# A change to a kernel

A Trainium2 kernel in Tile. Each change is traced through the code before it is run; then its result is given, and at the end why.

## The inputs

From the reference program:

~~~python
D_MODEL = 1024
BATCH = 1
SEQ = 512
DEPTH = 1
CTX_LEN = 256
GRID_W = 64
D_MIX = D_MODEL
D_ATTN = D_MIX // 2
D_CONV = D_MIX - D_ATTN
HEAD_DIM = 64
N_Q_HEADS = D_ATTN // HEAD_DIM
N_KV_HEADS = 2
GROUP = N_Q_HEADS // N_KV_HEADS
ROPE_AXIS_DIM = HEAD_DIM // 2
ROPE_THETA = 10000.0
Q_BLOCK = 128
CONV_WIDTH = 31
CONV_PAD = (CONV_WIDTH - 1) // 2
EPS = 1e-6
Q_LO, Q_HI = 0, D_ATTN
K_LO, K_HI = Q_HI, Q_HI + N_KV_HEADS * HEAD_DIM
V_LO, V_HI = K_HI, K_HI + N_KV_HEADS * HEAD_DIM
ZA_LO, ZA_HI = V_HI, V_HI + D_ATTN
GLU_LO, GLU_HI = ZA_HI, ZA_HI + 2 * D_CONV
ZC_LO, ZC_HI = GLU_HI, GLU_HI + D_CONV
D_IN = ZC_HI
DEPTH_2 = 2
BLOCK_Q = 128
LN_EPS = 1e-5
N_SB_HEADS = D_MODEL // (2 * HEAD_DIM)
N_DSA_HEADS = D_MODEL // (2 * HEAD_DIM)
N_IDX_HEADS = 4
IDX_DIM = 64
DSA_TOPK_MAX = 256
N_DIFF_HEADS = D_MODEL // (2 * HEAD_DIM)
DIFF_DIM = HEAD_DIM
D_FF = ((-(-8 * D_MODEL // 3)) + 255) // 256 * 256
SB_W = N_SB_HEADS * HEAD_DIM
DSA_W = N_DSA_HEADS * HEAD_DIM
def setup_inputs(seed=0):
    out = dict(first_inputs(seed))
    for name, value in second_inputs(seed + 1).items():
        if name != "x":
            out[name + "_2"] = value
    return out
def setup_inputs(seed=0):
    import zlib
    import numpy as np
    out = dict(_drawn_inputs(seed))
    spreads = {}
    factors = {'ctx': 3.462,
     'b_mod': 3.222,
     'norm_w': 3.027,
     'q_norm_w': 8.0,
     'k_norm_w': 8.0,
     'conv_b': 7.337,
     'conv_ln_w': 4.039,
     'conv_ln_b': 8.0,
     'b_pw': 6.151,
     'b_mod_2': 3.605,
     'lam_q1_2': 5.914,
     'lam_k1_2': 4.616,
     'lam_q2_2': 4.326,
     'lam_k2_2': 8.0,
     'subln_g_2': 23.225}
    for name, (base, spread) in spreads.items():
        noise = np.random.default_rng([zlib.crc32(name.encode()), seed]).standard_normal(out[name].shape)
        drawn = base * np.exp(spread * noise) if base else spread * noise
        out[name] = jnp.asarray(drawn.astype(out[name].dtype))
    for name, factor in factors.items():
        out[name] = (out[name] * factor).astype(out[name].dtype)
    return out
~~~

## The kernel

This version passes the check below. Parts that the changes do not touch are left out, as marked.

~~~python
import math
import numpy as np
import concourse.bacc as bacc
import concourse.bass as bass
import concourse.tile as tile
from concourse import mybir
from concourse.bass_utils import run_bass_kernel_spmd
F = mybir.dt.float32
R = mybir.dt.float32r
BF = mybir.dt.bfloat16
I32 = mybir.dt.int32
AF = mybir.ActivationFunctionType
OP = mybir.AluOpType
AX = mybir.AxisListType.X
PSUM = bass.MemoryType.PSUM
P = 128
T = 512
D = 1024
KT = D // P
CTX = 256
DFF = 2816
FT = DFF // P
CW = 31
# ... lines 24 to 27 left out
VECS = {}
# ... lines 29 to 42 left out
class Kern:
# ... lines 44 to 46 left out
        self.fill = []
    def nm(self, s):
        self.n += 1
        return f"{s}_{self.n}"
    def t(self, tag, bufs, name, dt=F, shape=(P, T)):
        return self.ph.tile(list(shape), dt, tag=tag, bufs=bufs, name=self.nm(name))
    def L(self, name):
        return self.lnp.tile([P, 256], F, tag="l", name=self.nm(name))
    def H(self, name):
        return self.hp.tile([P, T], R, tag="h", name=self.nm(name))
    def S(self, name, n=8):
        return self.sml.tile([P, n], F, tag="S", name=self.nm(name))
    def C(self, name, shape, dt=F):
        return self.cst.tile(list(shape), dt, tag=name, name=name)
    def pg(self, name="g"):
        return self.psg.tile([P, T], F, tag="g", name=self.nm(name))
    def ps(self, name="s"):
        w, n = self.pcfg["s"]
        return self.pph.tile([P, w * T], F, tag="s", bufs=n, name=self.nm(name))
    def pt(self, name="t"):
        return self.pph.tile([P, T], F, tag="t", bufs=self.pcfg["t"], name=self.nm(name))
    def pm(self, name="m"):
        return self.pph.tile([P, T], F, tag="m", bufs=self.pcfg["m"], name=self.nm(name))
    def vec(self, name, i=0, n=1):
        o, _ = VECS[name]
        return self.v[:, o + i:o + i + n]
    def low(self, n=4000):
        return self.tc.high_priority(-n)
    def boost(self, n=3000):
        return self.tc.high_priority(n)
    def tick(self, n=1):
        for _ in range(n):
            if self.fill:
                self.fill.pop(0)()
    def mm(self, out, lhsT, rhs, start, stop):
        self.nc.tensor.matmul(out, lhsT, rhs, start=start, stop=stop, skip_group_check=True)
    def hi(self, out, src, eng="act"):
        if eng == "act":
            self.nc.scalar.copy(out, src)
        else:
            self.nc.vector.tensor_copy(out, src)
    def lo(self, out, src, hi, eng="dve"):
        e = self.nc.vector if eng == "dve" else self.nc.gpsimd
        e.tensor_sub(out, src, hi.bitcast(F))
    def tt(self, out, a, b, op, eng="dve"):
        e = self.nc.vector if eng == "dve" else self.nc.gpsimd
        e.tensor_tensor(out, a, b, op)
    def stt(self, out, a, s, b, op0, op1):
        self.nc.vector.scalar_tensor_tensor(out, a, s, b, op0=op0, op1=op1)
    def ts(self, out, a, s1, s2=None, op0=OP.mult, op1=None, eng="dve"):
        e = self.nc.vector if eng == "dve" else self.nc.gpsimd
        if op1 is None:
            e.tensor_scalar(out, a, s1, None, op0=op0)
        else:
            e.tensor_scalar(out, a, s1, s2, op0=op0, op1=op1)
    def act_(self, out, a, f, bias=0.0, scale=1.0, accum=None):
        kw = {} if accum is None else {"accum_out": accum}
        self.last = self.nc.scalar.activation(out, a, f, bias=bias, scale=scale, **kw)
        return self.last
    def exp_ln_tables(self):
        with self.tc.issue_after(self.last.ins):
            self.nc.scalar.preload_act_table_set("natural_log_exp_and_others")
    def dump(self, name, ap):
        if self.dbg is not None and name in self.dbg:
            self.nc.sync.dma_start(self.dbg[name], ap)
    def load_w(self, src, nel, eh="act", el="pool"):
        raw = self.wraw.tile([P, 1024], F, tag="wr", name=self.nm("wr"))
        self.nc.sync.dma_start(raw[:, :nel], src)
        wh = self.whl.tile([P, 1024], R, tag="wh", name=self.nm("wh"))
# ... lines 116 to 120 left out
    def gemm(self, out, w, xs, sl, start=True, stop=True):
        wh, wl = w
        nk = len(xs)
        for i, (xh, xl) in enumerate(xs):
            a = slice(i * P, (i + 1) * P)
            self.mm(out, wh[:, a], xh[:, sl], start and i == 0, False)
            self.mm(out, wh[:, a], xl[:, sl], False, False)
            self.mm(out, wl[:, a], xh[:, sl], False, stop and i == nk - 1)
    def gemm_full(self, src, xs, sl, name="g", eh="act", el="pool"):
# ... lines 130 to 138 left out
    def gemm_v(self, src, xs, name, put):
        ws = [self.load_w(src[kh], 1024) for kh in range(2)]
        for tp in range(2):
# ... lines 142 to 154 left out
            with self.boost():
                put(tp, p)
            self.tick()
    def setup(self):
        nc, d = self.nc, self.d
        self.v = self.C("vec", [P, NVEC])
        nc.sync.dma_start(self.v, d["vec"])
        self.ident = self.C("ident", [P, P])
        nc.sync.dma_start(self.ident, d["ident"])
        self.identb = self.C("identb", [P, P], BF)
# ... lines 165 to 170 stand in the diff
        nc.vector.memset(self.blk[64:128, 64:128], 1.0)
        self.eps6 = self.C("eps6", [P, 1])
        nc.vector.memset(self.eps6, 1e-6)
        self.eps5 = self.C("eps5", [P, 1])
        nc.vector.memset(self.eps5, 1e-5)
        self.halfpi = self.C("halfpi", [P, 1])
        nc.vector.memset(self.halfpi, math.pi / 2)
        self.sgn = self.C("sgn", [P, 1])
        nc.sync.dma_start(self.sgn, d["sgn"])
    def masks(self):
        nc, d = self.nc, self.d
        tri = self.t("cv", 4, "tri", F, [P, 3 * P])
        nc.sync.dma_start(tri, d["tri"])
        self.m_qk = self.C("m_qk", [P, P], BF)
        nc.vector.tensor_copy(self.m_qk, tri[:, 0:P])
        self.m_kq = self.C("m_kq", [P, P], BF)
        nc.vector.tensor_copy(self.m_kq, tri[:, P:2 * P])
        self.ntri = self.C("ntri", [P, P], R)
        nc.vector.tensor_copy(self.ntri, tri[:, 2 * P:3 * P])
        self.nones = self.C("nones", [P, P], R)
# ... lines 191 to 197 stand in the diff
        nc.vector.tensor_copy(ang, pi)
        self.ts(ang, ang, self.vec("inv"))
        k = tm("k")
        magic = 1.5 * 2.0 ** 23
        self.ts(k, ang, 1.0 / TWO_PI, magic, OP.mult, OP.add)
        self.ts(k, k, -magic, None, OP.add)
# ... lines 204 to 206 left out
        for q in (a, b, c):
            self.stt(ang, k, -q, ang, OP.mult, OP.add)
        lim = 3.1415925
        self.ts(ang, ang, -lim, lim, OP.max, OP.min)
        self.c2 = self.C("rope2c", [P, T])
        self.s2 = self.C("rope2s", [P, T])
        sn = tm("sn")
        self.act_(sn, ang, AF.Sin)
# ... lines 215 to 248 stand in the diff
                for b in range(2):
                    c = (2 * hf + b) * P
                    nc.tensor.transpose(q[:, c:c + rows], sb[:rows, b * P:(b + 1) * P], self.ident[:rows, :rows])
            qv = q.rearrange("p (b r) -> p b r", b=4)
            for i, oi in enumerate(out):
                o = oi.rearrange("p (j b) -> p j b", b=4)
                bb = bias.rearrange("p (j b) -> p j b", b=4)
# ... lines 256 to 267 stand in the diff
            rounds.append(st + [plus])
        o = {n: m[:, i:i + 8] for n, i in (("sh_m", 0), ("sc_m", 8), ("g_m", 16), ("sh_f", 24), ("sc_f", 32), ("g_f", 40))}
        return rounds, o
    def rstd(self, out, src, eps, scale, t, newton=True):
        epst = {1e-6: self.eps6, 1e-5: self.eps5}[eps]
        self.act_(t, src, AF.Ln, bias=epst, scale=scale)
        self.act_(out, t, AF.Exp, scale=-0.5)
        if newton:
            self.stt(t, out, -0.5 * scale, out, OP.mult, OP.mult)
            self.stt(t, src, eps / scale, t, OP.add, OP.mult)
            self.stt(out, t, 1.5, out, OP.add, OP.mult)
    def block1(self, x):
# ... lines 280 to 341 stand in the diff
        bpw2 = self.C("bpw2", [P, 4])
# ... lines 343 to 352 stand in the diff
            self.stt(rs[:, :n], p, wcol, rs[:, :n], OP.mult, OP.mult)
            return rs
        KX = [[self.t("kv", 9, "kxh", R), self.t("kv", 9, "kxl", R)] for j in range(2)]
        KC = [self.t("kv", 9, "kc", R) for j in range(2)]
        KC = [[t[:, 0:CTX], t[:, CTX:T]] for t in KC]
        V = [self.t("kv", 9, "V", R) for j in range(3)]
        def vslot(i, j):
            return V[i // 2][:, (i % 2) * 256 + j * 128:(i % 2) * 256 + (j + 1) * 128]
        def put_kv(kn, n, dst):
            for j in range(2):
                a = slice(64 * j, 64 * j + 64)
# ... lines 364 to 366 left out
                self.hi(kh[o], kn[a, :n], "dve")
                self.lo(kl[a], kn[a, :n], kh[a], "dve")
                self.lo(kl[o], kn[a, :n], kh[a], "dve")
        def put_v(p, n, i0):
            vs = gt("vs")
            self.act_(vs[:, :n], p, AF.Copy, scale=0.5)
            t = self.pt("vt")
            for i in range(n // P):
                nc.tensor.transpose(t[:, i * P:(i + 1) * P], vs[:, i * P:(i + 1) * P], self.ident)
            for i in range(n // P):
                dst = V[(i0 + i) // 2][:, ((i0 + i) % 2) * 256:((i0 + i) % 2 + 1) * 256].rearrange("p (j h e) -> p j h e", j=2, h=2)
# ... lines 378 to 383 stand in the diff
        put_kv(head_norm(p[:, :CTX], self.vec("k_norm_w"), CTX), CTX, KC)
        p = self.pg("kx")
        self.gemm(p, wk, u, ALL)
        kr = head_norm(p, self.vec("k_norm_w"), T)
        self.rope(kr, self.c1, self.s1, kr, gt)
        put_kv(kr, T, KX)
        wv = self.load_w(W[5], 1024)
        p = self.pg("vc")
        self.gemm(p[:, :CTX], wv, uc, slice(0, CTX))
        put_v(p[:, :CTX], CTX, 4)
# ... lines 394 to 514 stand in the diff
        self.tt(out, src, c, OP.mult, "pool")
        self.tt(sh, sh, s, OP.mult, "dve")
        self.tt(out, out, sh, OP.add, "pool")
    def rope_psum(self, p, scale, tm):
        out = tm("rp")
        with self.boost():
            self.act_(out, p, AF.Copy, scale=scale)
        self.rope(out, self.c2, self.s2, out, tm)
        return out
    def split_stack(self, src, bufs):
        t1, t2 = self.t("qst", bufs, "qa", R), self.t("qst", bufs, "qb", R)
        self.hi(t1[0:64], src[0:64], "act")
        self.hi(t2[64:128], src[64:128], "act")
        self.lo(t1[64:128], src[0:64], t1[0:64], "dve")
        self.lo(t2[0:64], src[64:128], t2[64:128], "dve")
        return t1, t2
    def softmax(self, s, e, n):
        nc = self.nc
        m = self.S("m")
        nc.vector.tensor_reduce(m[:, 0:1], s, axis=AX, op=OP.max, negate=True)
        self.act_(e[:, :n], s, AF.Exp, bias=m[:, 0:1], accum=m[:, 1:2])
        nc.vector.reciprocal(m[:, 2:3], m[:, 1:2])
        self.ts(e[:, :n], e[:, :n], m[:, 2:3], 1.0, OP.mult, OP.mult, "pool")
        return e
    def head_out(self, o, hh, oh, ol, zs=None):
        nc = self.nc
        a = slice(64 * hh, 64 * hh + 64)
        f = self.t("o", 2, "of")
        b = slice(64 - 64 * hh, 128 - 64 * hh)
        nc.scalar.copy(f[b], o[64:128])
        self.tt(f[a], o[0:64], f[b], OP.add)
        if zs is not None:
# ... lines 547 to 583 stand in the diff
        self.tt(c, b, sc, OP.mult)
        self.tt(c, c, sh, OP.add)
        return a, c
    def even(self, h):
        nc, d = self.nc, self.d
        ALL = slice(0, T)
        W = d["w_even"]
        gt = lambda n, dt=F: self.t("gt", 5, n, dt)
        kk = self.rope_psum(self.gemm_full(W[12], h, ALL, "kk"), 1.0, gt)
        KD = [self.t("kd", 5, "kdh", R), self.t("kd", 5, "kdl", R)]
# ... lines 594 to 617 left out
        for qt in range(1, 4):
            n = (qt + 1) * P
            acc = self.t("sc", 3, "sc")
            for hh in range(4):
                s = self.ps("ix")
                qs = qi[hh][:, qt * P:(qt + 1) * P]
# ... lines 624 to 640 left out
        cat = [None] * 8
# ... lines 642 to 776 left out
    def odd(self, h):
        nc, d = self.nc, self.d
        ALL = slice(0, T)
        W = d["w_odd"]
        gt = lambda n, dt=F: self.t("gt", 5, n, dt)
# ... lines 782 to 792 left out
        sg = self.C("sg", [P, 1])
        self.ts(sg, self.vec("subln_g"), 1.0 - lam_init)
        cat = []
        def vdf(c):
            VV = [[self.t("vv", 8, "vh", R), self.t("vv", 8, "vl", R)] for _ in range(2)]
# ... lines 798 to 811 left out
        def attend(hd, qk, VV):
            qh, ql, kh_, kl_ = qk
            ar = []
            for qt in range(4):
                n = (qt + 1) * P
                qs = slice(qt * P, (qt + 1) * P)
                s2 = self.ps("sd")
# ... lines 819 to 835 left out
            pts = []
            for kt in range(4):
# ... lines 838 to 840 left out
                ph, pl = self.t("pt", 8, "ph", R), self.t("pt", 8, "pl", R)
# ... lines 842 to 853 left out
            sq = self.t("o", 3, "osq")
# ... lines 855 to 857 left out
            rs = self.t("o", 3, "ors")
            self.rstd(rs, pss, 1e-5, 1.0 / P, sq, newton=False)
            self.stt(rs, o, sg, rs, OP.mult, OP.mult)
            oh, ol = self.t("cat", 16, "cath", R), self.t("cat", 16, "catl", R)
# ... lines 862 to 864 left out
        VV = vdf(0)
        qk = qkp(0)
        for hd in range(8):
            V0, q0 = VV, qk
            attend(hd, q0, V0)
            if hd % 2 == 1 and hd < 7:
                VV = vdf((hd + 1) // 2)
            if hd < 7:
                qk = qkp(hd + 1)
        return cat
# ... lines 875 to 889 stand in the diff
        ALL = slice(0, T)
        a = []
        for m in range(FT):
            pg = self.gemm_full(d["w_gu"][l][2 * m], h, ALL, "fg")
            pu = self.gemm_full(d["w_gu"][l][2 * m + 1], h, ALL, "fu")
            s = self.t("fs", 2, "fs")
            silu = self.act_(s, pg, AF.Silu)
            self.tt(s, pu, s, OP.mult)
            ah, al = self.t("a", 44, "ah", R), self.t("a", 44, "al", R)
            self.hi(ah, s, "act")
# ... lines 900 to 905 left out
    def build(self, out):
        nc, tc, d = self.nc, self.tc, self.d
        from contextlib import ExitStack, contextmanager
        with ExitStack() as es:
# ... lines 910 to 916 left out
            self.wraw = pool("wraw", 3)
# ... lines 918 to 920 left out
            def phase(n, **cfg):
                with tc.tile_pool(name=n, bufs=1, reuse_waits="tile") as self.ph:
                    with tc.tile_pool(name=n + "p", bufs=1, space=PSUM, reuse_waits="tile") as self.pph:
                        self.pcfg = cfg
# ... lines 925 to 946 stand in the diff
                with phase(f"mix{l}", **(dict(s=(1, 3), t=3) if l == 0 else dict(s=(2, 2), t=2))):
                    if l == 0:
                        self.exp_ln_tables()
                        cat = self.even(h)
                        wo = d["w_out_even"]
                    else:
                        cat = self.odd(h)
                        wo = d["w_out_odd"]
                    for i in range(8):
                        self.dump(f"cat_{l}_{i}", cat[i][0].bitcast(F))
                    gm, bm = self.vec("ln_mix_g", 8 * l, 8), self.vec("ln_mix_b", 8 * l, 8)
                    ha, hc = self.affine(f"mx{l}", gm, bm, mm["sc_f"], mm["sh_f"])
                    ga, ba = self.C(f"gma{l}", [P, 8]), self.C(f"bma{l}", [P, 8])
                    self.ts(ga, gm, ALPHA)
                    self.ts(ba, bm, ALPHA)
                    h = []
                    def consume(r, hf, h=h, ha=ha, hc=hc, ga=ga, ba=ba):
# ... lines 964 to 984 stand in the diff
                        def late(*a):
                            nonlocal ha2, hc2
                            self.tick(100)
                            ha2, hc2 = self.affine("ff", gf, bf_, md[1]["sc_m"], md[1]["sh_m"])
                            self.ts(ga2, gf, ALPHA)
                            self.ts(ba2, bf_, ALPHA)
                            out_ln(*a)
                        ha2 = hc2 = None
                        ga2, ba2 = self.C("gfa", [P, 8]), self.C("bfa", [P, 8])
# ... lines 994 to 1013 left out
def layout(inputs):
# ... lines 1015 to 1017 left out
    vec = {
# ... lines 1019 to 1022 left out
        "k_norm_w": np.tile(g["k_norm_w"][0], 2)[:, None], "c": col(g["c"][0]), "c_ctx": col(g["c_ctx"]),
# ... lines 1024 to 1044 left out
    sg = np.where(r % 32 < 16, -1.0, 1.0)[:, None]
# ... lines 1046 to 1053 left out
    a["w_out"] = _tiles(g["w_out"][0], np.arange(1024), D)
    We = g["w_in_even_2"][0]
    Wp = np.concatenate([We, np.zeros((D, 60), np.float32)], axis=1)
    cols = np.concatenate([
# ... lines 1058 to 1063 left out
    a["w_odd"] = _tiles(Wo, np.concatenate([_rope_cols(0, 16), _rope_cols(1024, 16)]), D)
    a["w_odd_v"] = _vtiles(Wo[:, 2048:3072])
    a["w_out_odd"] = _tiles(g["w_out_odd_2"][0], np.arange(1024), D)
    gu = np.stack([g["w_gate_2"], g["w_up_2"]])
    a["w_gu"] = np.ascontiguousarray(gu.reshape(2, 2, KT, P, FT, P).transpose(1, 4, 0, 3, 2, 5)).reshape(2, 2 * FT, P, D)
    a["w_down"] = np.stack([_tiles(g["w_down_2"][l], np.arange(1024), DFF) for l in range(2)])
    return a
def build_nc(arrays, dbg_names=()):
    nc = bacc.Bacc("TRN2", target_bir_lowering=False, num_devices=1)
# ... lines 1073 to 1079 stand in the diff
    arrays = layout(inputs)
    nc = build_nc(arrays)
    r = run_bass_kernel_spmd(nc, [arrays], core_ids=[0])
    o = np.asarray(r.results[0]["out"]).reshape(D, T)
    return np.ascontiguousarray(o.T).reshape(1, T, D)
~~~

## The check

Each version is built for the chip and then run in the instruction-level simulator with its race detector on. The run must end, and the outputs must be finite and agree with the reference within bounds. A version can fail by a data race, a semaphore race, a deadlock, NaN or inf, wrong values, a read of memory that it has not written, or a refusal by the build. The simulator fills memory that was never written with NaN and refuses most reads of bytes that still belong to an earlier tile. Tile gives a tile its slot at its first write; tiles of one tag take their slots in the order in which the code first writes them, while other ready work may be reordered; a deadlock over slots is found when the kernel is built.

## Change 1, to the kernel above

~~~diff
--- before.py
+++ after.py
@@ -165,6 +165,10 @@
         nc.vector.tensor_copy(self.identb, self.ident)
         self.ones = self.C("ones", [P, P])
         nc.vector.memset(self.ones, 1.0)
+        self.nmean = {}
+        for n in (512, 1024):
+            self.nmean[n] = self.C(f"nmean{n}", [P, P])
+            nc.vector.memset(self.nmean[n], -1.0 / n)
         self.blk = self.C("blk", [P, P])
         nc.vector.memset(self.blk, 0.0)
         nc.vector.memset(self.blk[0:64, 0:64], 1.0)
@@ -191,7 +195,7 @@
         nc.vector.tensor_scalar(self.nones, self.ones, -1.0, None, op0=OP.mult)
     def rope_tables_2(self):
         nc, d = self.nc, self.d
-        tm = lambda n, dt=F: self.t("p", 4, n, dt)
+        tm = lambda n, dt=F: self.t("cat", 8, n, dt)
         pi = tm("posi", I32)
         nc.sync.dma_start(pi, d["pos"].partition_broadcast(P))
         ang = tm("ang")
@@ -215,34 +219,31 @@
         self.ts(self.s2, sn, self.sgn)
         self.act_(sn, ang, AF.Abs)
         self.act_(self.c2, sn, AF.Sin, bias=self.halfpi, scale=-1.0)
-    def silu_col(self, cols, name):
-        st = self.C(name, [P, 8, 32])
+    def silu_col(self, cols, st):
         self.nc.vector.memset(st, 0.0)
         for i, c in enumerate(cols):
             self.act_(st[:, :, i], c, AF.Silu)
         return st
-    def mod_round(self, src, st, nch, bias, out):
+    def mod_round(self, src, st, nch, bias, out, raws=(("wm", 2, 1024),)):
         nc = self.nc
         box = []
+        cnt = [0]
         def step(k, j2):
             if not box:
-                if "m" in self.pcfg:
-                    box.extend((self.pm("mod"), self.pm("modt")))
-                else:
-                    p = self.ps("mod")
-                    box.extend((p[:, 0:T], p[:, T:2 * T]))
+                box.append(self.pm("mod") if "m" in self.pcfg else self.ps("mod"))
             p = box[0]
-            if "m" in self.pcfg:
-                raw = self.t("wm", 2, "wm", F, (P, 1024))
-            else:
-                raw = self.wraw.tile([P, 1024], F, tag="wr", name=self.nm("wm"))
-            nc.sync.dma_start(raw, src[k][:, j2 * T:(j2 + 2) * T])
             for j in range(j2, j2 + 2):
-                self.mm(p[32 * j:32 * j + 32, 0:T], st[:, k, :], raw[:, (j - j2) * T:(j - j2 + 1) * T], k == 0, k == KT - 1)
+                o = (j - j2) * T
+                tag, bufs, w = raws[cnt[0] % len(raws)]
+                if o % w == 0:
+                    cnt[0] += 1
+                    r = self.t(tag, bufs, "wm", F, (P, w))
+                    nc.sync.dma_start(r, src[k][:, j * T:j * T + w])
+                self.mm(p[32 * j:32 * j + 32, 0:T], st[:, k, :], r[:, o % w:o % w + T], k == 0, k == KT - 1)
         def end():
             p = box[0]
             rows = 32 * nch
-            q = box[1]
+            q = self.pt("modt")
             for hf in range(2):
                 sb = self.L("modr")
                 nc.vector.tensor_copy(sb[:rows], p[:rows, hf * 256:(hf + 1) * 256])
@@ -256,12 +257,12 @@
                 for j in range(nch):
                     self.tt(o[:, j, :], qv[:, :, 32 * j + i], bb[:, j, :], OP.add)
         return [(lambda k=k, j2=j2: step(k, j2)) for k in range(KT) for j2 in range(0, nch, 2)] + [end]
-    def mods2(self, l):
+    def mods2(self, l, raw):
         m = self.C(f"mod2_{l}", [P, 48])
         rounds = []
         for r in range(3):
             st = self.mod_round(self.d["w_mod_2"][l][:, :, r * 2048:(r + 1) * 2048], self.st2, 4,
-                                self.vec("b_mod_2", 48 * l + 16 * r, 16), [m[:, 16 * r:16 * r + 16]])
+                                self.vec("b_mod_2", 48 * l + 16 * r, 16), [m[:, 16 * r:16 * r + 16]], raw[r])
             def plus(r=r):
                 for i in ((8,), (16,), (32, 40))[r]:
                     self.ts(m[:, i:i + 8], m[:, i:i + 8], 1.0, None, OP.add)
@@ -280,62 +281,76 @@
         nc, d = self.nc, self.d
         ALL = slice(0, T)
         gt = lambda n, dt=F: self.t("gt", 4, n, dt)
+        st = self.silu_col([self.vec("c", 0, 8), self.vec("c_ctx", 0, 8)], self.t("st", 1, "st1", F, (P, 8, 32)))
+        self.st2 = self.silu_col([self.vec("c_2", 0, 8)], self.C("st2", [P, 8, 32]))
+        m1 = [self.C("mod1x", [P, 24]), self.C("mod1c", [P, 16])]
+        self.rope_tables_2()
+        self.exp_ln_tables()
+        mod1 = self.mod_round(d["w_mod"][:, :, 0:2048], st, 4, self.vec("b_mod", 0, 16), [m[:, 0:16] for m in m1], [(t, {"kv": 9, "qst": 4, "cat": 8}[t], T) for t in ("kv", "cat", "qst", "kv", "cat")])
+        for f in mod1[:6]:
+            f()
         for k in range(KT):
             nc.sync.dma_start(x[k], d["xT"][k])
+        u = [(self.H("uh"), self.H("ul")) for _ in range(KT)]
+        xn = []
+        def meansq(src, n, rs):
+            acc = [None, None]
+            for k, xk in enumerate(src):
+                sq = gt("sq")
+                self.act_(sq, xk, AF.Square)
+                j = k % 2
+                if acc[j] is None:
+                    acc[j] = sq
+                else:
+                    self.tt(acc[j], acc[j], sq, OP.add)
+            p = self.pt("ssx")
+            parts = [a[:, o:o + n] for a in acc for o in range(0, T, n)]
+            for i, a in enumerate(parts):
+                self.mm(p[:, :n], self.ones, a, i == 0, i == len(parts) - 1)
+            self.rstd(rs[:, :n], p[:, :n], 1e-6, 1.0 / D, gt("sd")[:, :n])
+        rx, rc = self.t("zs", 2, "rx"), self.t("zs", 2, "rc")
+        meansq(x, T, rx)
+        for k in range(KT):
+            xn.append(self.t("gl", 4, "xn") if k % 2 else self.t("p", 4, "xn", F, (P, 768))[:, :T])
+            self.tt(xn[k], x[k], rx, OP.mult)
+        for f in mod1[6:]:
+            f()
         cx = []
         for k in range(4):
             t = self.t("pt", 8, "cx")
             nc.sync.dma_start(t, d["ctxT"][k])
             cx.append(t)
-        st = self.silu_col([self.vec("c", 0, 8), self.vec("c_ctx", 0, 8)], "st1")
-        self.st2 = self.silu_col([self.vec("c_2", 0, 8)], "st2")
-        self.rope_tables_2()
-        self.exp_ln_tables()
-        m1 = [self.C("mod1x", [P, 24]), self.C("mod1c", [P, 16])]
-        for f in self.mod_round(d["w_mod"][:, :, 0:2048], st, 4, self.vec("b_mod", 0, 16), [m[:, 0:16] for m in m1]):
-            f()
+        meansq(cx, CTX, rc)
         nw = self.vec("norm_w", 0, 8)
         A1 = [self.C(f"A1{i}", [P, 8]) for i in range(2)]
         for i in range(2):
             self.stt(A1[i], m1[i][:, 8:16], 1.0, nw, OP.add, OP.mult)
-        pxc = self.ps("ssx")
-        for k in range(4):
-            sq = gt("sq")
-            self.act_(sq, cx[k], AF.Square)
-            for hf in range(2):
-                self.mm(pxc[:, T:T + CTX], self.ones, sq[:, hf * CTX:(hf + 1) * CTX], k == 0 and hf == 0, k == 3 and hf == 1)
+        def norm_split(src, w, a, b, oh, ol, eng, el):
+            t = gt("un")
+            if eng == "act":
+                self.act_(t[:, :w], src, AF.Identity, bias=b, scale=a)
+            else:
+                self.ts(t[:, :w], src, a, b, OP.mult, OP.add)
+            self.hi(oh, t[:, :w], "dve")
+            self.lo(ol, t[:, :w], oh, el)
         for k in range(KT):
-            sq = gt("sq")
-            self.act_(sq, x[k], AF.Square)
-            self.mm(pxc[:, 0:T], self.ones, sq, k == 0, k == KT - 1)
-        rc, rx = self.t("zs", 2, "rc"), self.t("zs", 2, "rx")
-        self.rstd(rc[:, :CTX], pxc[:, T:T + CTX], 1e-6, 1.0 / D, gt("sd")[:, :CTX])
-        self.rstd(rx, pxc[:, 0:T], 1e-6, 1.0 / D, gt("sd"))
-        def norm_split(src, rs, a, b, w, oh, ol):
-            t = gt("un")
-            self.tt(t[:, :w], src, rs, OP.mult)
-            self.act_(t[:, :w], t[:, :w], AF.Identity, bias=b, scale=a)
-            self.hi(oh, t[:, :w], "dve")
-            self.lo(ol, t[:, :w], oh, "pool")
+            norm_split(xn[k], T, A1[0][:, k:k + 1], m1[0][:, k:k + 1], u[k][0], u[k][1],
+                       ("act", "dve")[k % 2], ("dve", "pool")[k % 2])
+            self.dump(f"u{k}", u[k][0].bitcast(F))
         uc = []
         for k in range(KT):
             t = self.t("cat", 8, "uc", R)
-            norm_split(cx[k // 2][:, (k % 2) * CTX:(k % 2 + 1) * CTX], rc[:, :CTX], A1[1][:, k:k + 1], m1[1][:, k:k + 1], CTX,
-                       t[:, 0:CTX], t[:, CTX:T])
+            c = cx[k // 2][:, (k % 2) * CTX:(k % 2 + 1) * CTX]
+            self.tt(c, c, rc[:, :CTX], OP.mult)
+            norm_split(c, CTX, A1[1][:, k:k + 1], m1[1][:, k:k + 1], t[:, 0:CTX], t[:, CTX:T], "act", "pool")
             uc.append((t[:, 0:CTX], t[:, CTX:T]))
-        u = []
-        for k in range(KT):
-            h, l = self.H("uh"), self.H("ul")
-            norm_split(x[k], rx, A1[0][:, k:k + 1], m1[0][:, k:k + 1], T, h, l)
-            u.append((h, l))
-            self.dump(f"u{k}", h.bitcast(F))
         self.masks()
-        self.c1, self.s1 = self.t("cv", 4, "rope1c"), self.t("cv", 4, "rope1s")
+        self.c1, self.s1 = self.t("rp1", 2, "rope1c"), self.t("rp1", 2, "rope1s")
         nc.sync.dma_start(self.c1, d["rope1"][0])
         nc.sync.dma_start(self.s1, d["rope1"][1])
         gate = m1[0][:, 16:24]
-        r2, md = self.mods2(0)
-        self.fill = self.mod_round(d["w_mod"][:, :, 2048:3072], st, 2, self.vec("b_mod", 16, 8), [gate]) + r2[0]
+        r2, md = self.mods2(0, [[("qst", 4, T)]] * 3)
+        self.fill = self.mod_round(d["w_mod"][:, :, 2048:3072], st, 2, self.vec("b_mod", 16, 8), [gate], [("qst", 4, T)]) + r2[0]
         W = d["w_in1"]
         cw2 = self.C("cw2", [P, 4 * CW])
         self.ts(cw2, self.vec("conv_w", 0, 4 * CW), 0.5)
@@ -343,10 +358,10 @@
         self.ts(bpw2, self.vec("b_pw", 0, 4), 2.0)
         wq8 = self.C("wq8", [P, 1])
         self.ts(wq8, self.vec("q_norm_w"), 0.125)
-        def head_norm(p, wcol, n):
+        def head_norm(p, wcol, n, pool=None):
             sq = gt("hsq")
             self.act_(sq[:, :n], p, AF.Square)
-            pp = self.pt("hss")
+            pp = (pool or self.pt)("hss")
             self.mm(pp[:, :n], self.blk, sq[:, :n], True, True)
             rs = gt("hrs")
             self.rstd(rs[:, :n], pp[:, :n], 1e-6, 1.0 / 64, sq[:, :n])
@@ -378,6 +393,96 @@
                 s = t[:, i * P:(i + 1) * P].rearrange("p (j e) -> p j e", j=2)
                 self.hi(dst[:, :, 0, :], s, "act")
                 self.lo(dst[:, :, 1, :], s, dst[:, :, 0, :], "dve")
+        qst = []
+        def query_gate(m):
+            p = self.gemm_full(W[m], u, ALL, "q")
+            q = gt("q")
+            with self.boost():
+                nc.scalar.copy(q, p)
+            za = self.gemm_full(W[6 + m], u, ALL, "za")
+            with self.boost():
+                zs[m] = silu2(za, "zs", 2, "zs")
+            qn = head_norm(q, wq8, T, self.pg)
+            self.rope(qn, self.c1, self.s1, qn, gt)
+            qst.extend(self.split_stack(qn, 4))
+        cat = [None] * 8
+        zs = [None] * 4
+        gl = [None] * 4
+        cv = [None] * 4
+        def silu2(p, tag, bufs, name):
+            t = self.t(tag, bufs, name)
+            self.act_(t, p, AF.Tanh, scale=0.5)
+            self.stt(t, t, 1.0, p, OP.add, OP.mult)
+            return t
+        def glu(i):
+            pb = self.gemm_full(W[14 + i], u, ALL, "gb")
+            sg = self.t("cvt", 1, "sg")
+            with self.boost():
+                self.act_(sg, pb, AF.Tanh, scale=0.5)
+            pa = self.gemm_full(W[10 + i], u, ALL, "ga")
+            gl[i] = self.t("gl", 4, "glu")
+            with self.boost():
+                self.stt(gl[i], sg, 1.0, pa, OP.add, OP.mult)
+        def conv(i):
+            acc = self.t("cv", 4, "cv")
+            wb = i * CW
+            mid = CW // 2
+            self.ts(acc, gl[i], cw2[:, wb + mid:wb + mid + 1], self.vec("conv_b", i), OP.mult, OP.add)
+            for j in range(CW):
+                o = j - mid
+                if o == 0:
+                    continue
+                lo, hi = max(0, -o), min(T, T - o)
+                self.stt(acc[:, lo:hi], gl[i][:, lo + o:hi + o], cw2[:, wb + j:wb + j + 1], acc[:, lo:hi], OP.mult, OP.add)
+            cv[i] = acc
+        def conv_pool(i):
+            acc = self.t("cv", 4, "cv")
+            wb = i * CW
+            mid = CW // 2
+            self.act_(acc, gl[i], AF.Identity, scale=cw2[:, wb + mid:wb + mid + 1], bias=self.vec("conv_b", i))
+            for j in range(CW):
+                o = j - mid
+                if o == 0:
+                    continue
+                lo, hi = max(0, -o), min(T, T - o)
+                for a, b in ((lo, 256), (256, hi)):
+                    t = self.L("ct")
+                    self.act_(t[:, :b - a], gl[i][:, a + o:b + o], AF.Copy, scale=cw2[:, wb + j:wb + j + 1])
+                    self.tt(acc[:, a:b], acc[:, a:b], t[:, :b - a], OP.add, "pool")
+            cv[i] = acc
+        def attend(m):
+            oh, ol = self.t("cat", 8, "cath", R), self.t("cat", 8, "catl", R)
+            for hh in range(2):
+                stq = qst[2 * m + hh]
+                j = (2 * m + hh) // 4
+                o = None
+                for half in range(2):
+                    pr = self.attend_probs(stq, half, KX[j], KC[j])
+                    pts = []
+                    for k2 in range(3):
+                        t = self.pt("pt")
+                        for kt in (2 * k2, 2 * k2 + 1):
+                            for qt in range(2):
+                                c = (kt % 2) * 256 + qt * P
+                                nc.tensor.transpose(t[:, c:c + P], pr[qt][:, kt * P:(kt + 1) * P], self.ident)
+                        ph, pl = self.t("pt", 8, "ph", R), self.t("pt", 8, "pl", R)
+                        self.hi(ph, t, "act")
+                        self.lo(pl, t, ph, "dve")
+                        pts.append((ph, pl))
+                    if o is None:
+                        o = self.pt("o1")
+                    oo = o[:, half * 256:(half + 1) * 256]
+                    for kt in range(6):
+                        c = slice((kt % 2) * 256, (kt % 2 + 1) * 256)
+                        ph, pl = pts[kt // 2]
+                        self.mm(oo, vslot(kt, j), ph[:, c], kt == 0, False)
+                        self.mm(oo, vslot(kt, j), pl[:, c], False, kt == 5)
+                self.head_out(o, hh, oh, ol, zs[m])
+            cat[m] = (oh, ol)
+        glu(0)
+        with self.low():
+            conv(0)
+        self.tick(8)
         wk = self.load_w(W[4], 1024)
         p = self.pg("kc")
         self.gemm(p[:, :CTX], wk, uc, slice(0, CTX))
@@ -394,121 +499,79 @@
         p = self.pg("vx")
         self.gemm(p, wv, u, ALL)
         put_v(p, T, 0)
-        qst = []
+        self.tick(100)
+        query_gate(0)
         for m in range(4):
-            p = self.gemm_full(W[m], u, ALL, "q")
-            qn = head_norm(p, wq8, T)
-            self.rope(qn, self.c1, self.s1, qn, gt)
-            qst += list(self.split_stack(qn, 8))
-        cat = [None] * 8
-        zs = [None] * 4
-        gl = [None] * 4
-        cv = [None] * 4
-        def silu2(p, tag, bufs, name):
-            t = self.t(tag, bufs, name)
-            self.act_(t, p, AF.Tanh, scale=0.5)
-            self.stt(t, t, 1.0, p, OP.add, OP.mult)
-            return t
-        def gate_a(m):
-            za = self.gemm_full(W[6 + m], u, ALL, "za")
-            with self.boost():
-                zs[m] = silu2(za, "zs", 2, "zs")
-        def glu(i):
-            pb = self.gemm_full(W[14 + i], u, ALL, "gb")
-            sg = self.t("cvt", 1, "sg")
-            with self.boost():
-                self.act_(sg, pb, AF.Tanh, scale=0.5)
-            pa = self.gemm_full(W[10 + i], u, ALL, "ga")
-            gl[i] = self.t("gl", 2, "glu")
-            with self.boost():
-                self.stt(gl[i], sg, 1.0, pa, OP.add, OP.mult)
-        def conv(i):
-            acc = self.t("cv", 4, "cv")
-            wb = i * CW
-            mid = CW // 2
-            self.ts(acc, gl[i], cw2[:, wb + mid:wb + mid + 1], self.vec("conv_b", i), OP.mult, OP.add)
-            for j in range(CW):
-                o = j - mid
-                if o == 0:
-                    continue
-                lo, hi = max(0, -o), min(T, T - o)
-                self.stt(acc[:, lo:hi], gl[i][:, lo + o:hi + o], cw2[:, wb + j:wb + j + 1], acc[:, lo:hi], OP.mult, OP.add)
-            cv[i] = acc
-        def attend(m):
-            oh, ol = self.t("cat", 8, "cath", R), self.t("cat", 8, "catl", R)
-            for hh in range(2):
-                stq = qst[2 * m + hh]
-                j = (2 * m + hh) // 4
-                pr = []
-                for qt in range(4):
-                    s = self.ps("s1")
-                    qs = stq[:, qt * P:(qt + 1) * P]
-                    for (a, b, kk) in ((0, 512, KX[j]), (512, 768, KC[j])):
-                        self.mm(s[:, a:b], qs, kk[0], True, False)
-                        self.mm(s[:, a:b], qs, kk[1], False, True)
-                    pr.append(self.softmax(s[:, :768], self.t("p", 4, "p", F, (P, 768)), 768))
-                o = None
-                for g in (range(0, 4), range(4, 6)):
-                    pts = []
-                    for kt in g:
-                        t = self.pt("pt")
-                        for qt in range(4):
-                            nc.tensor.transpose(t[:, qt * P:(qt + 1) * P], pr[qt][:, kt * P:(kt + 1) * P], self.ident)
-                        ph, pl = self.t("pt", 8, "ph", R), self.t("pt", 8, "pl", R)
-                        self.hi(ph, t, "act")
-                        self.lo(pl, t, ph, "dve")
-                        pts.append((ph, pl))
-                    if o is None:
-                        o = self.pt("o1")
-                    for kt, (ph, pl) in zip(g, pts):
-                        self.mm(o, vslot(kt, j), ph, kt == 0, False)
-                        self.mm(o, vslot(kt, j), pl, False, kt == 5)
-                self.head_out(o, hh, oh, ol, zs[m])
-            cat[m] = (oh, ol)
-        gate_a(0)
-        attend(0)
-        glu(0)
-        with self.low():
-            conv(0)
-        gate_a(1)
-        attend(1)
-        glu(1)
-        with self.low():
-            conv(1)
-        gate_a(2)
-        attend(2)
-        glu(2)
-        with self.low():
-            conv(2)
-        gate_a(3)
-        attend(3)
-        glu(3)
-        conv(3)
-        zc = []
-        for i in range(2):
-            zc.append(silu2(self.gemm_full(W[18 + i], u, ALL, "zc"), "pt", 8, "zcs"))
-        for sl in (slice(0, 256), slice(256, 512)):
-            self.ln_core(cv, sl, 1e-6, 512)
-        yl = []
-        for i in range(4):
-            self.ts(cv[i], cv[i], self.vec("conv_ln_w", i), self.vec("conv_ln_b", i), OP.mult, OP.add)
-            sl = silu2(cv[i], "gt", 4, "ys")
-            h, l = self.t("qst", 8, "yh", R), self.t("qst", 8, "yl", R)
-            self.hi(h, sl, "dve")
-            self.lo(l, sl, h, "pool")
-            yl.append((h, l))
-        for i in range(2, 4):
-            zc.append(silu2(self.gemm_full(W[18 + i], u, ALL, "zc"), "gt", 4, "zcs"))
+            attend(m)
+            if m < 3:
+                glu(m + 1)
+                with self.low():
+                    (conv_pool if m + 1 == 2 else conv)(m + 1)
+                query_gate(m + 1)
+        zc = [silu2(self.gemm_full(W[18 + i], u, ALL, "zc"), "gl", 4, "zcs") for i in range(4)]
+        self.tick(100)
+        self.fill = r2[1] + r2[2]
+        for m in range(KT):
+            p = self.pg("ya")
+            self.gemm(p, self.load_w(d["w_out"][m][:, 0:512], 512), cat[:4], ALL)
+            self.stt(x[m], p, gate[:, m:m + 1], x[m], OP.mult, OP.add)
+            self.tick(2)
+        with self.boost():
+            for sl in (slice(0, 256), slice(256, 512)):
+                sm = self.L("lsum")
+                for i in range(4):
+                    self.ln_sum(sm, cv, i, sl)
+                self.ln_core(cv, sl, 1e-6, sm, 512)
+            yl = []
+            for i in range(4):
+                self.ts(cv[i], cv[i], self.vec("conv_ln_w", i), self.vec("conv_ln_b", i), OP.mult, OP.add)
+                sl = silu2(cv[i], "gt", 4, "ys")
+                h, l = self.t("pt", 8, "yh", R), self.t("pt", 8, "yl", R)
+                self.hi(h, sl, "dve")
+                self.lo(l, sl, h, "pool")
+                yl.append((h, l))
         for i in range(4):
             pw = self.gemm_full(d["w_pw"][i], yl, ALL, "pw")
             y = zc[i]
             self.stt(y, pw, bpw2[:, i:i + 1], y, OP.add, OP.mult)
-            h, l = self.t("pt", 8, "cath", R), self.t("pt", 8, "catl", R)
+            h, l = self.t("kv", 9, "cath", R), self.t("kv", 9, "catl", R)
             self.act_(h, y, AF.Copy, scale=0.25)
             self.stt(l, y, 0.25, h.bitcast(F), OP.mult, OP.subtract)
             cat[4 + i] = (h, l)
-        self.tick(100)
-        return cat, gate, r2, md
+            self.tick(2)
+        return cat, gate, md
+    def attend_probs(self, stq, half, kx, kc):
+        nc = self.nc
+        sc = None
+        sx = []
+        for qt in range(2):
+            qs = stq[:, (2 * half + qt) * P:(2 * half + qt + 1) * P]
+            s = self.ps("s1")
+            self.mm(s, qs, kx[0], True, False)
+            self.mm(s, qs, kx[1], False, True)
+            sx.append(s)
+        sc = self.ps("s1c")
+        for qt in range(2):
+            qs = stq[:, (2 * half + qt) * P:(2 * half + qt + 1) * P]
+            o = sc[:, qt * CTX:(qt + 1) * CTX]
+            self.mm(o, qs, kc[0], True, False)
+            self.mm(o, qs, kc[1], False, True)
+        m = self.S("m", 8)
+        for qt in range(2):
+            nc.vector.tensor_reduce(m[:, qt:qt + 1], sx[qt], axis=AX, op=OP.max, negate=True)
+        nc.vector.tensor_reduce(m[:, 2:4], sc.rearrange("p (q k) -> p q k", q=2), axis=AX, op=OP.max, negate=True)
+        self.tt(m[:, 0:2], m[:, 0:2], m[:, 2:4], OP.min)
+        pr = []
+        for qt in range(2):
+            e = self.t("p", 4, "p", F, (P, 768))
+            self.act_(e[:, 0:T], sx[qt], AF.Exp, bias=m[:, qt:qt + 1], accum=m[:, 4 + qt:5 + qt])
+            self.act_(e[:, T:], sc[:, qt * CTX:(qt + 1) * CTX], AF.Exp, bias=m[:, qt:qt + 1], accum=m[:, 6 + qt:7 + qt])
+            pr.append(e)
+        self.tt(m[:, 4:6], m[:, 4:6], m[:, 6:8], OP.add)
+        nc.vector.reciprocal(m[:, 2:4], m[:, 4:6])
+        for qt in range(2):
+            self.ts(pr[qt], pr[qt], m[:, 2 + qt:3 + qt], 1.0, OP.mult, OP.mult, "pool")
+        return pr
     def rope(self, src, c, s, out, tm):
         sh = tm("sh")
         self.nc.vector.stream_shuffle(sh, src, SHUF)
@@ -547,37 +610,37 @@
             self.tt(f[a], f[a], zs[a], OP.mult, "pool")
         self.hi(oh[a], f[a], "act")
         self.lo(ol[a], f[a], oh[a], "dve")
-    def ln_core(self, r, sl, eps, n):
+    def ln_sum(self, sm, r, i, sl):
+        if i == 1:
+            self.tt(sm, r[0][:, sl], r[1][:, sl], OP.add)
+        elif i > 1:
+            self.tt(sm, sm, r[i][:, sl], OP.add)
+    def ln_core(self, r, sl, eps, sm, n):
         nt = len(r)
-        sm = self.L("lsum")
-        self.tt(sm, r[0][:, sl], r[1][:, sl], OP.add, "pool")
-        for i in range(2, nt):
-            self.tt(sm, sm, r[i][:, sl], OP.add, "pool")
         p = self.pt("lmean")
-        self.mm(p[:, 0:256], self.ones, sm, True, True)
-        self.act_(sm, p[:, 0:256], AF.Copy, scale=1.0 / n)
+        self.mm(p[:, 0:256], self.nmean[n], sm, True, True)
         q = p[:, 256:512]
         acc = [None, None]
         for i in range(nt):
-            self.tt(r[i][:, sl], r[i][:, sl], sm, OP.subtract)
+            self.tt(r[i][:, sl], r[i][:, sl], p[:, 0:256], OP.add)
             sq = self.L("lsq")
             self.act_(sq, r[i][:, sl], AF.Square)
             j = i % 2
             if acc[j] is None:
                 acc[j] = sq
             else:
-                self.tt(acc[j], acc[j], sq, OP.add, ("dve", "pool")[j])
+                self.tt(acc[j], acc[j], sq, OP.add)
         for j in range(2):
             self.mm(q, self.ones, acc[j], j == 0, j == 1)
         rs = self.L("lrs")
         self.rstd(rs, q, eps, 1.0 / n, sm)
         for i in range(nt):
             self.tt(r[i][:, sl], r[i][:, sl], rs, OP.mult)
-    def hsplit(self, src, a, b, oh, ol, tm):
+    def hsplit(self, src, a, b, oh, ol, tm, el="pool"):
         h = tm("h")
         self.act_(h, src, AF.Identity, bias=b, scale=a)
         self.hi(oh, h, "dve")
-        self.lo(ol, h, oh, "pool")
+        self.lo(ol, h, oh, el)
     def affine(self, name, g, b, sc, sh):
         a, c = self.C(name + "a", [P, 8]), self.C(name + "c", [P, 8])
         self.tt(a, g, sc, OP.mult)
@@ -875,15 +938,19 @@
     def out_ln(self, src, xs, gcol, xa, consume):
         nm = 8
         H = [slice(0, 256), slice(256, 512)]
-        split = 4 if len(xs) == 8 else 6
+        split = 2 if len(xs) == 8 else 5
+        sm = [self.L("lsum") for _ in H]
         for m in range(split):
             p = self.gemm_full(src[m], xs, slice(0, T), "y")
             self.stt(xa[m], p, gcol[:, m:m + 1], xa[m], OP.mult, OP.add)
-        for hf in H:
+            for k in range(2):
+                self.ln_sum(sm[k], xa, m, H[k])
+        for k, hf in enumerate(H):
             for m in range(split, nm):
-                p = self.gemm_full(src[m], xs, hf, "y")
+                p = self.gemm_full(src[m], xs, hf, "y", el=("dve", "pool")[m % 2])
                 self.stt(xa[m][:, hf], p[:, :256], gcol[:, m:m + 1], xa[m][:, hf], OP.mult, OP.add)
-            self.ln_core(xa, hf, 1e-5, D)
+                self.ln_sum(sm[k], xa, m, hf)
+            self.ln_core(xa, hf, 1e-5, sm[k], D)
             consume(xa, hf)
     def ffn(self, l, h, xa, gf, consume):
         d = self.d
@@ -925,22 +992,22 @@
                         yield
             self.setup()
             x = [xp.tile([P, T], F, tag=f"x{k}", name=f"x{k}") for k in range(KT)]
-            with phase("b1", s=(2, 2), t=2):
-                cat, gate, r2, md0 = self.block1(x)
+            with phase("b1", s=(1, 3), t=3):
+                cat, gate, md0 = self.block1(x)
                 for i in range(8):
                     self.dump(f"cat1h{i}", cat[i][0].bitcast(F))
                 md = [md0, None]
                 h = [(self.H("hh"), self.H("hl")) for _ in range(KT)]
-                self.fill = r2[1] + r2[2]
                 for m in range(KT):
-                    p = self.gemm_full(d["w_out"][m], cat, slice(0, T), "y")
-                    self.tick(4)
+                    p = self.pg("yc")
+                    self.gemm(p, self.load_w(d["w_out"][m][:, 512:1024], 512), cat[4:], slice(0, T))
                     self.stt(x[m], p, gate[:, m:m + 1], x[m], OP.mult, OP.add)
                     self.hsplit(x[m], md0["sc_m"][:, m:m + 1], md0["sh_m"][:, m:m + 1], h[m][0], h[m][1],
-                                lambda n: self.t("gt", 4, n))
+                                lambda n: self.t("gt", 4, n), ("dve", "pool")[m % 2])
                     self.dump(f"x1_{m}", x[m])
                     self.dump(f"h0_{m}", h[m][0].bitcast(F))
                     self.ts(x[m], x[m], ALPHA)
+                    self.tick(3)
                 self.tick(100)
             for l in range(2):
                 mm = md[l]
@@ -964,21 +1031,21 @@
                         if not h:
                             h.extend((self.H("hh"), self.H("hl")) for _ in range(KT))
                         for m in range(KT):
-                            self.hsplit(r[m][:, hf], ha[:, m:m + 1], hc[:, m:m + 1], h[m][0][:, hf], h[m][1][:, hf], self.L)
+                            self.hsplit(r[m][:, hf], ha[:, m:m + 1], hc[:, m:m + 1], h[m][0][:, hf], h[m][1][:, hf], self.L, ("dve", "pool")[m % 2])
                         for m in range(KT):
                             self.ts(r[m][:, hf], r[m][:, hf], ga[:, m:m + 1], ba[:, m:m + 1], OP.mult, OP.add, "pool")
                     self.out_ln(wo, cat, mm["g_m"], x, consume)
                 gf, bf_ = self.vec("ln_ffn_g", 8 * l, 8), self.vec("ln_ffn_b", 8 * l, 8)
                 with phase(f"ffn{l}", m=2, t=2):
                     if l == 0:
-                        rr, md[1] = self.mods2(1)
+                        rr, md[1] = self.mods2(1, [[("wm", 2, 1024)]] * 3)
                         self.fill = rr[0] + rr[1] + rr[2]
                         h2 = []
                         def consume2(r, hf):
                             if not h2:
                                 h2.extend((self.H("hh"), self.H("hl")) for _ in range(KT))
                             for m in range(KT):
-                                self.hsplit(r[m][:, hf], ha2[:, m:m + 1], hc2[:, m:m + 1], h2[m][0][:, hf], h2[m][1][:, hf], self.L)
+                                self.hsplit(r[m][:, hf], ha2[:, m:m + 1], hc2[:, m:m + 1], h2[m][0][:, hf], h2[m][1][:, hf], self.L, ("dve", "pool")[m % 2])
                             for m in range(KT):
                                 self.ts(r[m][:, hf], r[m][:, hf], ga2[:, m:m + 1], ba2[:, m:m + 1], OP.mult, OP.add, "pool")
                         out_ln = self.out_ln
@@ -1073,7 +1140,7 @@
     d = {n: nc.dram_tensor(n, v.shape, mybir.dt.from_np(v.dtype), kind="ExternalInput").ap() for n, v in arrays.items()}
     out = nc.dram_tensor("out", (KT, P, T), F, kind="ExternalOutput").ap()
     dbg = {n: nc.dram_tensor("dbg_" + n, (P, T), F, kind="ExternalOutput").ap() for n in dbg_names}
-    with tile.TileContext(nc) as tc:
+    with tile.TileContext(nc, schedule_with_timeline_sim=True) as tc:
         Kern(nc, tc, d, dbg).build(out)
     return nc
 def kernel(**inputs):
~~~

### Trace

1. Hunks in order.
- `setup`: constants `nmean512` and `nmean1024`.
- `rope_tables_2`: scratch moves from `p` (4) to `cat` (8).
- `silu_col` takes its tile; `mod_round` gets a `raws` list, one PSUM tile from `pm`/`ps`, and `pt("modt")`; `mods2` passes `raw[r]`.
- `block1`: modulation split around the x norm, `meansq`, `xn` in `gl`/`p`, c1/s1 in `rp1`, `query_gate`, `conv_pool`, `attend_probs`, `qst` 8→4, `gl` 2→4, w_out in two halves.
- `ln_sum`/`ln_core`: running sums, mean left in PSUM. `hsplit` gets `el`.
- `out_ln`: split 2 or 5, two `lsum` tiles.
- `build`: b1 uses `s=(1,3), t=3`; `build_nc`: `schedule_with_timeline_sim=True`.

2. `mod_round`, `w=512`: with j2=0, j=0 gives o=0, a new tile; j=1 gives o=512, 512%512=0, another tile; the slice is `r[:, 0:512]`. With `("wm", 2, 1024)`: o=0 makes the tile by DMA of 1024 columns; o=512 gives 512%1024=512, reusing `r` inside the same call and reading 512:1024. Last trip j2=2, j=3: DMA columns 1536:2048 for w=512, inside 2048. `r` is never read before assignment because each `step` begins at o=0. The four j groups write partitions 0, 32, 64, 96. The PSUM page of the Trainium skill makes the zero region per bank and 32-partition quadrant, so their starts do not clear each other.

3. `end` uses `q = self.pt("modt")`, 512 columns, one bank. Every column read through `qv` at `32*j+i` lies under a transpose of `rows` columns. Both b1 and ffn configure `t`. In b1 `"m"` is absent, so `ps("mod")` is [P,512], enough for `0:T`. Banks in b1: 3+3=6, where before 2·2+2=6.

4. Could slots cycle in the early part? `cat`: pi, ang, k, sn, then raws freed by matmuls, then eight `uc`, then eight cath/catl. `uc` is last read by the `vc` gemm, before `attend(0)`. `kv`: raws, then 4+2+3=9 tiles, then eight conv cath/catl after `attend(3)` has read KX, KC, V. `gl`: four odd `xn`, four glu, four zc; a zc waits only for a conv, which needs only its glu. `p`: four even `xn`, then probabilities. `pt`: cx 4, ph/pl, yh/yl 8. Every waiter depends on earlier code, so no cycle shows.

5. `qst` with 4 slots: fills draw raws from it. `self.tick(100)` drains the list (9 + 18 entries) before `query_gate(0)`. `query_gate(m)` writes two tiles, and `attend(m)` reads `qst[2m]`, `qst[2m+1]`. Order is q0, a0, q1, a1, so at most four are live. `r2[1]+r2[2]` begins only after `attend(3)`.

6. `meansq(x)`: sq0 and sq1 become the accumulators, sq2..sq7 rotate through the two remaining `gt` slots, and `sd` follows. For cx, n=256 gives four parts: two accumulators of two halves each. Eight context chunks are thus summed into one [P,256], as four tiles hold two each. `rx` and `rc` fill `zs`; `zs[0]` is written after both are spent. `norm_split` writes `t` before `hi` and `lo`; scalars are [P,1]; the pool variant reads SBUF only.

7. `query_gate`: q, hsq, hrs, sh are four `gt` tiles, exactly the four slots; q ends at the `stt` that makes rs, hsq at `rstd`. `silu2` and `zs` are defined below the function but before its first call. `hss` uses `pg` after q and za have been emptied into SBUF.

8. `attend_probs`: two s1 tiles plus s1c equal three `s` slots. In s1c, qt=0 finishes both matmuls before qt=1 starts; the second start clears bits, not data, and group 0 has nothing more to add. Maxima: `m[:,0:2]` and `m[:,2:4]` hold negated maxima, so `OP.min` gives the negated maximum of both parts. Exp writes e[0:512] and e[512:768] with sums in m[4:6], m[6:8]; their sum is inverted into m[2:4]. All columns used are written first.

9. `attend`: k2=0 packs kt 0,1; k2=2 packs kt 4,5, reading `pr[qt][:, 640:768]` at the end. ph column `(kt%2)*256` matches c. `vslot(4,j)` and `vslot(5,j)` are the context values put at i0=4. o1 occupies one of three `t` slots during half 1, leaving two for transposes. Half 1's start clears the bank's bits after half 0's last add, so data survive. ph/pl need 6 of 8.

10. `conv_pool(2)`: o=-15 gives lo=15, ranges 15:256 (reads 0:241) and 256:512 (reads 241:497). o=15 gives hi=497, reading up to 512. Widths never exceed 256. The scale operand is [P,1], which the ScalarE page allows as a pointer. Pool adds touch SBUF only.

11. `ln_core`: `nmean` holds -1/n, so adding p subtracts the mean. n is 512 or 1024, both keys. The last DVE read of p[:,0:256] may be ready beside `mm(q, ones, acc[0])` in the same bank: is that a collision? Tile serializes any two engines on one bank within a tensor, so it is ordered. The q start does not erase p's data. `sm` becomes rstd scratch after its matmul read.

12. `out_ln`: m=0 writes nothing into sm, m=1 writes `r[0]+r[1]`, later m accumulate. Split 2 and split 5 both include m=1 in the first loop, so both halves are initialised. During half 0, sm0, sm1, acc0, acc1 and one lsq are live: five `l` tiles, where four sufficed before. The depth of `lnp` is in left-out lines; nothing printed refutes five. In ffn `late` ticks before calling it, so no modr interleaves.

13. w_out halves: columns 0:512 go with cat[:4], 512:1024 with cat[4:]; both add `gate*p` into x[m]. Gate was finished by the first drain; sh_m and sc_m come from `r2[0]`, also drained. `cat, gate, md0` matches the return.

14. Space in b1: gl +4096, rp1 +4096, st +1024, qst −8192, constants +1024−1024 bytes: +1 KiB per partition. The total cannot be formed.

15. Weighing: no wrong index, unwritten read or slot cycle follows from the printed lines. The riskiest new access is the DVE read of the mean in PSUM beside the q matmul, closed by Tile's bank tracking around `self.tt(r[i][:, sl], r[i][:, sl], p[:, 0:256], OP.add)`. What remains is the unseen `lnp` depth, which would show as a deadlock. The forecast is a pass.

Verdict before the run: it passes the check (chance of passing: 75 in 100).

### Result

The version passed the check.

## Why change 1 passed

A near version deadlocked:

~~~text
DeadlockException: Deadlock detected!
Tile s1c_195_920 (needed by I-921, InstMatmult from kernel.py::82) is waiting for a slot of tag 's' of pool 'b1p' (bufs=3); all of that tag's slots are held by mod_147_626, s1_193_914, s1_194_917.
Tile cv_371_1751 (needed by I-1752, InstTensorScalarPtr from kernel.py::101) is waiting for a slot of tag 'cv' of pool 'b1' (bufs=4); all of that tag's slots are held by cv_132_548, cv_271_1266, rope1c_105_448, rope1s_106_449.
Tile za_384_1842 (needed by I-1849, InstMatmult from kernel.py::82) is waiting for a slot of tag 'g' of pool 'psg' (bufs=2); all of that tag's slots are held by q_272_1298, q_372_1783.
[cut]
~~~

From that version to this one (the hunks that bear on the fault; 8 others are left out):

~~~diff
--- before.py
+++ after.py
@@ -225,15 +225,17 @@
             self.act_(st[:, :, i], c, AF.Silu)
         return st
-    def mod_round(self, src, st, nch, bias, out, raw=("wm", 2, 1024)):
+    def mod_round(self, src, st, nch, bias, out, raws=(("wm", 2, 1024),)):
         nc = self.nc
         box = []
-        tag, bufs, w = raw
+        cnt = [0]
         def step(k, j2):
             if not box:
-                box.extend((self.pm("mod"), self.pm("modt")) if "m" in self.pcfg else (self.ps("mod"), self.ps("modt")))
+                box.append(self.pm("mod") if "m" in self.pcfg else self.ps("mod"))
             p = box[0]
             for j in range(j2, j2 + 2):
                 o = (j - j2) * T
+                tag, bufs, w = raws[cnt[0] % len(raws)]
                 if o % w == 0:
+                    cnt[0] += 1
                     r = self.t(tag, bufs, "wm", F, (P, w))
                     nc.sync.dma_start(r, src[k][:, j * T:j * T + w])
@@ -242,5 +244,5 @@
             p = box[0]
             rows = 32 * nch
-            q = box[1]
+            q = self.pt("modt")
             for hf in range(2):
                 sb = self.L("modr")
@@ -342,10 +346,10 @@
             uc.append((t[:, 0:CTX], t[:, CTX:T]))
         self.masks()
-        self.c1, self.s1 = self.t("cv", 4, "rope1c"), self.t("cv", 4, "rope1s")
+        self.c1, self.s1 = self.t("rp1", 2, "rope1c"), self.t("rp1", 2, "rope1s")
         nc.sync.dma_start(self.c1, d["rope1"][0])
         nc.sync.dma_start(self.s1, d["rope1"][1])
         gate = m1[0][:, 16:24]
-        r2, md = self.mods2(0, [("pt", 8, T), ("qst", 6, T), ("qst", 6, T)])
-        self.fill = self.mod_round(d["w_mod"][:, :, 2048:3072], st, 2, self.vec("b_mod", 16, 8), [gate], ("pt", 8, T)) + r2[0]
+        r2, md = self.mods2(0, [[("qst", 4, T)]] * 3)
+        self.fill = self.mod_round(d["w_mod"][:, :, 2048:3072], st, 2, self.vec("b_mod", 16, 8), [gate], [("qst", 4, T)]) + r2[0]
         W = d["w_in1"]
         cw2 = self.C("cw2", [P, 4 * CW])
@@ -355,8 +359,8 @@
         wq8 = self.C("wq8", [P, 1])
         self.ts(wq8, self.vec("q_norm_w"), 0.125)
-        def head_norm(p, wcol, n):
+        def head_norm(p, wcol, n, pool=None):
             sq = gt("hsq")
             self.act_(sq[:, :n], p, AF.Square)
-            pp = self.pt("hss")
+            pp = (pool or self.pt)("hss")
             self.mm(pp[:, :n], self.blk, sq[:, :n], True, True)
             rs = gt("hrs")
@@ -391,8 +395,15 @@
                 self.lo(dst[:, :, 1, :], s, dst[:, :, 0, :], "dve")
         qst = []
-        def query(m):
-            qn = head_norm(self.gemm_full(W[m], u, ALL, "q"), wq8, T)
+        def query_gate(m):
+            p = self.gemm_full(W[m], u, ALL, "q")
+            q = gt("q")
+            with self.boost():
+                nc.scalar.copy(q, p)
+            za = self.gemm_full(W[6 + m], u, ALL, "za")
+            with self.boost():
+                zs[m] = silu2(za, "zs", 2, "zs")
+            qn = head_norm(q, wq8, T, self.pg)
             self.rope(qn, self.c1, self.s1, qn, gt)
-            qst.extend(self.split_stack(qn, 6))
+            qst.extend(self.split_stack(qn, 4))
         cat = [None] * 8
         zs = [None] * 4
@@ -478,6 +500,6 @@
         self.gemm(p, wv, u, ALL)
         put_v(p, T, 0)
-        query(0)
-        gate_a(0)
+        self.tick(100)
+        query_gate(0)
         for m in range(4):
             attend(m)
~~~

The easiest place to break is the three-slot PSUM tag `s` in `b1`. `attend_probs` holds two `s1` tiles and then needs `s1c`, so all three slots must be free of modulation.

`self.tick(100)` before `query_gate(0)` secures this. It runs whatever is left of the 9 + 18 fill entries, `end` included, so every `mod` tile opened by then has its last reader in code ahead of the first `s1`. `self.fill = r2[1] + r2[2]` comes only after `attend(3)`.

The near version lacked that drain. Its message has `s1c_195_920` waiting while `mod_147_626`, `s1_193_914` and `s1_194_917` hold the tag. The round open there was likely waiting in turn: its later weight tiles came from `("pt", 8, T)`, the tag of the probability tiles, which need `s1c`.

The rule is from Tile: a slot is taken at first write, one tag's tiles in code order. The message shows the holders; it is cut, so the full cycle is not printed.

The other two lines are answered as well. The rope tables leave `cv` for `rp1`. `q` is copied out of PSUM, with `hss` taken from `pg`, so `q` no longer holds `g` through `head_norm`. Taking `modt` from `pt` only in `end` removes a further demand on `s`. Which of these was needed alone is not run.

On a chip. No chip run of this version is shown, and a pass in the simulator leaves that open.

The trace in hindsight. The pass was reached with the main risk half seen. Step 5 decided it, through "`self.tick(100)` drains the list", but used the line only for `qst`. Step 8 counted "three `s` slots" without asking whether a `mod` tile still held one.

Step 4 is false in "a conv, which needs only its glu": each conv also takes `self.t("cv", 4, "cv")`, the tag on which the near version's `cv_371_1751` waited, and step 4 never checked `cv`. Other recounted figures hold, including the 1 KiB growth in step 14.

Step 12 rested on the left-out depth of `lnp`; the pass settles that this build finds no deadlock there. Step 15 ranked the PSUM mean read first, not the `s` slots.

To carry over. When background work run in ticks shares a slot tag with a consumer needing all the tag's slots, check that every open round, its closing step included, is drained in code before that consumer's first write.
